# A change to a kernel

A Trainium2 kernel in Tile. Each change is traced through the code before it is run; then its result is given, and at the end why.

## The inputs

From the reference program:

~~~python
D_MODEL = 1024
BATCH = 1
SEQ = 256
DEPTH = 2
N_MIXERS = 4
N_HEADS = 4
HEAD_DIM = 64
MIX_WIDTH = N_HEADS * HEAD_DIM
D_FF = 2816
PLE_DIM = 256
NORM_EPS = 1e-6
NEG_BIG = -1e30
POS_BIG = 1e30
GATE_FLOOR = 1e-20
NSA_CMP_BLOCK = 32
NSA_CMP_STRIDE = 16
NSA_SEL_BLOCK = 64
NSA_TOP_N = 16
NSA_WINDOW = 512
NSA_Q_CHUNK = 64
NSA_CMP_HIDDEN = 128
NSA_WIDTHS = (MIX_WIDTH, HEAD_DIM, HEAD_DIM, HEAD_DIM, HEAD_DIM, HEAD_DIM, HEAD_DIM, 3 * N_HEADS)
HGRN_CHUNK = 32
HGRN_WIDTHS = (MIX_WIDTH, MIX_WIDTH, MIX_WIDTH, MIX_WIDTH)
RET_CHUNK = 64
RET_ROPE_BASE = 10000.0
RET_GN_EPS = 1e-5
RET_WIDTHS = (MIX_WIDTH, MIX_WIDTH, MIX_WIDTH, MIX_WIDTH)
RWKV_W_RANK = 64
RWKV_A_RANK = 64
RWKV_G_RANK = 128
RWKV_GN_EPS = 64e-5
RWKV_WIDTHS = (MIX_WIDTH, MIX_WIDTH, MIX_WIDTH, RWKV_W_RANK, RWKV_A_RANK, RWKV_G_RANK)
RWKV_IN = sum(RWKV_WIDTHS)
GROUP_WIDTHS = (sum(NSA_WIDTHS), sum(HGRN_WIDTHS), sum(RET_WIDTHS), RWKV_IN)
D_IN = sum(GROUP_WIDTHS)
~~~

The reference program's inputs, by name, type and shape:

~~~text
x: float32 [1, 256, 1024]
p: float32 [2, 1, 256, 256]
norm_mix: float32 [2, 1024]
w_in: float32 [2, 1024, 3724]
nsa_pos_k: float32 [2, 32, 64]
nsa_pos_v: float32 [2, 32, 64]
nsa_cmp_k1: float32 [2, 2048, 128]
nsa_cmp_k2: float32 [2, 128, 64]
nsa_cmp_v1: float32 [2, 2048, 128]
nsa_cmp_v2: float32 [2, 128, 64]
hgrn_lb_logits: float32 [2, 256]
hgrn_norm: float32 [2, 256]
ret_norm_g: float32 [2, 256]
ret_norm_b: float32 [2, 256]
rwkv_mu: float32 [2, 1024]
rwkv_w0: float32 [2, 256]
rwkv_w_up: float32 [2, 64, 256]
rwkv_a0: float32 [2, 256]
rwkv_a_up: float32 [2, 64, 256]
rwkv_g_up: float32 [2, 128, 256]
rwkv_k_k: float32 [2, 256]
rwkv_k_a: float32 [2, 256]
rwkv_r_k: float32 [2, 256]
rwkv_norm_g: float32 [2, 256]
rwkv_norm_b: float32 [2, 256]
w_branch: float32 [2, 4, 256, 1024]
w_gate: float32 [2, 4, 1024, 1024]
b_gate: float32 [2, 4, 1024]
w_out: float32 [2, 1024, 1024]
norm_ffn: float32 [2, 1024]
w_ffn_gate: float32 [2, 1024, 2816]
w_ffn_up: float32 [2, 1024, 2816]
w_ffn_down: float32 [2, 2816, 1024]
norm_ple: float32 [2, 1024]
w_ple_gate: float32 [2, 1024, 1024]
w_ple_proj: float32 [2, 256, 1024]
norm_final: float32 [1024]
~~~

## The kernel

This version passes the check below. Parts that the changes do not touch are left out, as marked.

~~~python
import contextlib
import math
import numpy as np
import concourse.bass as bass
import concourse.tile as tile
from concourse import mybir
import concourse._compat as _compat
def _quiet(msg, *args, **kwargs):
    kwargs.pop("level", None)
_compat.warn_once_per_call_stack = _quiet
_compat.log.warn_once_per_call_stack = _quiet
try:
    bass.log.warn_once_per_call_stack = _quiet
except Exception:
    pass
F32 = mybir.dt.float32
F32R = mybir.dt.float32r
BF = mybir.dt.bfloat16
I32 = mybir.dt.int32
AF = mybir.ActivationFunctionType
OP = mybir.AluOpType
AX = mybir.AxisListType
PS = bass.MemoryType.PSUM
P = 128
L = 2
T = 256
DM = 1024
DFF = 2816
NF = DFF // P
EPS = 1e-6
V_MIX, V_FFN, V_PLE, V_BG = 0, 8, 16, 24
V_HN, V_RG, V_RB, V_MU, V_W0, V_A0, V_KK, V_KA, V_RK, V_NG, V_NB, V_LB = 56, 58, 60, 62, 70, 72, 74, 76, 78, 80, 82, 84
V_NF = 88
NV = 96
S_VEC = 0
S_WAU, S_GUP, S_K2, S_V2, S_PK, S_PV = (NV + x for x in (0, 256, 512, 640, 704, 720))
NS = S_PV + 16
C_ID, C_COS, C_SIN, C_DEC = 0, 128, 384, 640
C_RM = C_DEC + 4 * 256
C_CM = C_RM + 256
C_SEL = C_CM + 32
C_BD = C_SEL + 2
C_CS = C_BD + 128
NC_ = C_CS + 32
C_XM = NC_
C_HM = C_XM + 384
C_CA = C_HM + 288
C_NM = C_CA + 32
NCALL = C_NM + 256
LEVELS = (1, 2, 4, 8, 16, 32)
QUADS = (1, 4, 16)
BUFS = {"A": 18, "B": 13, "U": 6, "T": 6, "Y0": 2, "Y1": 2, "Y2": 2, "Y3": 2, "M": 4}
WRAW, WSPL = 4, 3
PBUFS = {"pA": 2, "pB": 3, "mm": 3}
def shape_constants():
    c = np.zeros((P, NCALL), np.float32)
    a = np.arange(P)
    c[:, C_ID:C_ID + P] = np.eye(P)
    inv = 10000.0 ** (-np.arange(0, 64, 2, dtype=np.float64) / 64)
    ang = np.arange(T, dtype=np.float32)[None, :] * inv.astype(np.float32)[a % 32][:, None]
    c[:, C_COS:C_COS + T] = np.cos(ang.astype(np.float64))
    c[:, C_SIN:C_SIN + T] = np.sin(ang.astype(np.float64)) * np.where(a % 64 < 32, 1.0, -1.0)[:, None]
    lg = np.log(1.0 - np.exp2(-5.0 - np.arange(4, dtype=np.float64)))
    for h in range(4):
        for blk, (s0, t0) in enumerate(((0, 0), (0, P))):
            dp = (t0 + a)[None, :] - (s0 + a)[:, None]
            dec = np.where(dp >= 0, np.exp(np.maximum(dp, 0) * lg[h]), 0.0) * 0.125
            o = C_DEC + h * 256 + blk * P
            c[:, o:o + P] = dec
    s = (a % 64)[:, None]
    t = np.arange(64)[None, :]
    strict, incl = (s < t), (s <= t)
    c[:, C_RM:C_RM + 64] = strict
    c[:, C_RM + 64:C_RM + 128] = incl
    c[:, C_RM + 128:C_RM + 192] = incl
    c[:, C_RM + 192:C_RM + 256] = strict
    for i, m in enumerate(LEVELS):
        ok = (s // (2 * m) == t // (2 * m)) & (s % (2 * m) < m) & (t % (2 * m) >= m)
        c[:, C_XM + 64 * i:C_XM + 64 * (i + 1)] = ok
    sc = a % 64
    o = C_HM
    for m in QUADS:
        for b in range(16 // m):
            for n in (3, 2, 1):
                for w in range(n * m):
                    c[:, o] = (sc // (4 * m) == b) & (sc % (4 * m) // m == w // m)
                    o += 1
    c[:, C_NM:C_NM + P] = np.where(a[None, :] <= a[:, None], 0.0, -1e30)
    c[:, C_NM + P:C_NM + 2 * P] = c[:, C_NM:C_NM + P]
    for tc_ in range(2):
        n = np.arange(16)[None, :]
        ok = (n < 15) & (n * 16 + 31 <= (tc_ * P + a)[:, None])
        c[:, C_CA + 16 - 16 * tc_:C_CA + 32 - 16 * tc_] = np.where(ok, 0.0, -1e30)
        c[:, C_CM + 16 * tc_:C_CM + 16 * tc_ + 16] = ok
    c[:64, C_SEL] = 1.0
    c[64:, C_SEL + 1] = 1.0
    for q in range(4):
        for i in range(2):
            for n in range(15):
                c[32 * q + 16 * i + n, C_CS + 16 * i + n] = 1.0
                c[32 * q + 16 * i + 15, C_CS + 16 * i + n] = 1.0
    c[:64, C_BD:C_BD + 64] = 1.0
    c[64:, C_BD + 64:C_BD + 128] = 1.0
    return c
class Trunk:
    def __init__(self, nc, tc, ins, out):
        self.nc, self.tc, self.ins, self.out = nc, tc, ins, out
    def t(self, shape, tag, dt=F32, bufs=1):
        self.n += 1
        return self.act.tile(list(shape), dt, tag=tag, name=f"{tag}_{self.n}", bufs=bufs)
    def g(self, shape, stream=None, dt=F32):
        s = stream or self.stream
        return self.t(shape, s, dt, bufs=BUFS[s])
    def ps(self, shape, kind=None):
        kind = kind or "p" + self.stream
        self.n += 1
        return self.psp.tile(list(shape), F32, tag=kind, name=f"{kind}_{self.n}", bufs=PBUFS[kind])
    def run(self):
        tc = self.tc
        self.n = 0
        with (
            tc.tile_pool(name="const", bufs=1) as self.cst,
            tc.tile_pool(name="act", bufs=1) as self.act,
            tc.tile_pool(name="w", bufs=1) as self.wp,
            tc.tile_pool(name="ps", bufs=1, space=PS) as self.psp,
        ):
            self.body()
    @contextlib.contextmanager
    def lane(self, name, after=()):
        tc, p = self.tc, self.lanes
        tc.cur_priority = max([p[name]] + [p[a] for a in after])
        yield
        p[name] = tc.cur_priority
    def w_load(self, src, parts=1):
        nc = self.nc
        n = src.shape[-1]
        self.n += 1
        raw = self.wp.tile([P, 1024], F32, tag="wr", name=f"wr{self.n}", bufs=WRAW)
        hi = self.wp.tile([P, 1024], F32R, tag="wh", name=f"wh{self.n}", bufs=WSPL)
        lo = self.wp.tile([P, 1024], F32R, tag="wl", name=f"wl{self.n}", bufs=WSPL)
        self.wcount += 1
        e = nc.gpsimd if self.wcount % 4 == 3 else nc.vector
        if self.lo_plan:
            e = nc.gpsimd if self.lo_plan.pop(0) == "P" else nc.vector
        for i in range(0, n, n // parts):
            s = slice(i, i + n // parts)
            self.last_load = nc.sync.dma_start(raw[:, s], src[:, s])
            nc.scalar.activation(hi[:, s], raw[:, s], AF.Copy)
            e.tensor_sub(lo[:, s], raw[:, s], hi[:, s])
        return hi, lo
    def w_tiles(self, src, parts=1):
        tiles = []
        for g in src:
            hi, lo = self.w_load(g, parts)
            tiles += [(hi[:, i:i + P], lo[:, i:i + P]) for i in range(0, g.shape[-1], P)]
        return tiles
    def mm3(self, out, whi, wlo, xhi, xlo, start, stop):
        mm = self.nc.tensor.matmul
        mm(out, wlo, xhi, start=start, stop=False)
        mm(out, whi, xlo, start=False, stop=False)
        mm(out, whi, xhi, start=False, stop=stop)
    def mm2(self, out, w, x, start, stop):
        for q in (0, 64):
            self.nc.tensor.matmul(out[q:q + 64], w[:, q:q + 64], x, start=start, stop=stop, tile_position=(0, q),
                                  skip_group_check=True)
    def gemm_chunk(self, out, src, xs):
        k = 0
        for g in src:
            hi, lo = self.w_load(g)
            n = g.shape[-1] // P
            for i in range(n):
                s = slice(i * P, (i + 1) * P)
                self.mm3(out, hi[:, s], lo[:, s], xs[k][0], xs[k][1], k == 0, k == len(xs) - 1)
                k += 1
        assert k == len(xs)
    def gemm_pair(self, ps, srcs, xs, late=0):
        if not late:
            for c in range(2):
                self.gemm_chunk(ps[:, c], srcs[c], xs)
            return
        n = len(xs)
        w = [self.ahead.pop(0) if self.ahead else self.w_tiles(srcs[c]) for c in range(2)]
        for ks in (range(n - late), range(n - late, n)):
            for c in range(2):
                for k in ks:
                    hi, lo = w[c][k]
                    mm = self.nc.tensor.matmul
                    mm(ps[:, c], lo, xs[k][0], start=c == 0 and k == 0, stop=False, skip_group_check=True)
                    mm(ps[:, c], hi, xs[k][1], start=False, stop=False, skip_group_check=True)
                    mm(ps[:, c], hi, xs[k][0], start=False, stop=k == n - 1, skip_group_check=True)
    def pair(self, srcs, xs, late=0, kind="mm", split=False):
        if not split:
            ps = self.ps([P, 2, T], kind)
            self.gemm_pair(ps, srcs, xs, late)
            return [(0, ps)]
        parts = []
        for c, k in enumerate(("mm", "pA")):
            ps = self.ps([P, 1, T], k)
            self.gemm_chunk(ps[:, 0], srcs[c], xs)
            parts.append((c, ps))
        return parts
    def rsqrt(self, src, n, scale, add, mx=None):
        nc = self.nc
        x = self.t([P, n], f"rs_x{n}{self.stream}", bufs=2)
        if mx is None:
            nc.vector.tensor_scalar(x, src, scale, add, op0=OP.mult, op1=OP.add)
        else:
            nc.vector.tensor_scalar(x, src, mx, None, op0=OP.max)
        i = self.t([P, n], f"rs_i{n}{self.stream}", I32, bufs=2)
        nc.vector.tensor_scalar(i, x.bitcast(I32), -0.5, float(0x5F1FFFF9), op0=OP.mult, op1=OP.add)
        s = i.bitcast(F32)
        u = self.t([P, n], f"rs_u{n}{self.stream}", bufs=2)
        z = self.t([P, n], f"rs_z{n}{self.stream}", bufs=2)
        y = self.t([P, n], f"rs_y{n}{self.stream}", bufs=2)
        c = 0.703952253
        nc.vector.tensor_mul(u, x, s)
        nc.vector.tensor_mul(u, u, s)
        nc.vector.scalar_tensor_tensor(z, u, -2.38924456, s, op0=OP.add, op1=OP.mult)
        nc.vector.scalar_tensor_tensor(u, z, c * c, x, op0=OP.mult, op1=OP.mult)
        nc.vector.tensor_mul(u, u, z)
        nc.vector.tensor_scalar(z, z, -0.375 * c, None, op0=OP.mult)
        nc.vector.scalar_tensor_tensor(u, u, -10.0 / 3.0, u, op0=OP.add, op1=OP.mult)
        nc.vector.scalar_tensor_tensor(y, u, 5.0, z, op0=OP.add, op1=OP.mult)
        return y
    def h_done(self, ch, gcol, tag=None, first=False, part=None):
        nc = self.nc
        p, c = divmod(ch, 2)
        hc = self.h[:, ch]
        if gcol is not None:
            if c == 0:
                if tag is None:
                    self.xp[p] = (self.xh[:, ch:ch + 2, :], self.xl[:, ch:ch + 2, :])
                else:
                    self.xp[p] = (self.g([P, 2, T], tag[p], F32R), self.g([P, 2, T], tag[p], F32R))
            hi, lo = self.xp[p]
            nc.scalar.activation(hi[:, c], hc, AF.Copy, scale=gcol(ch))
            nc.vector.scalar_tensor_tensor(lo[:, c], hc, gcol(ch), hi[:, c], op0=OP.mult, op1=OP.subtract)
        if p < 3 and c == 0:
            return
        if (c == 0 or p < 3) and not (part and part.start):
            sq = self.sqr = self.g([P, 2, T], "B")
        sq = self.sqr
        if first:
            if c == 1:
                nc.gpsimd.tensor_mul(sq, self.h[:, ch - 1:ch + 1], self.h[:, ch - 1:ch + 1])
        elif p == 3:
            ts = part or slice(0, T)
            self.last_sq = nc.scalar.activation(sq[:, c, ts], hc[:, ts], AF.Square)
            if ts.stop < T:
                return
        else:
            nc.scalar.activation(sq, self.h[:, ch - 1:ch + 1], AF.Square)
        if p == 0:
            self.acc = sq
        elif p < 3 - (gcol is None):
            nc.gpsimd.tensor_add(self.acc, self.acc, sq)
        if p == 2:
            self.accs = [self.acc, sq] if gcol is None else [self.acc]
            for a in self.accs:
                nc.gpsimd.tensor_add(a[:, 0], a[:, 0], a[:, 1])
            self.accs = [a[:, 0] for a in self.accs]
        elif p == 3 and c == 1:
            self.accs += [sq[:, 0], sq[:, 1]]
            if gcol is not None:
                nc.gpsimd.tensor_add(sq[:, 0], sq[:, 0], sq[:, 1])
                self.accs.pop()
    def h_stat(self, last=False):
        nc = self.nc
        ps = self.ps([P, 512], "pB")
        n = len(self.accs)
        for i, a in enumerate(self.accs):
            for tc_ in range(2):
                nc.tensor.matmul(ps[:, tc_:tc_ + 1], a[:, tc_ * P:(tc_ + 1) * P], self.inv_dm,
                                 start=i == 0 and tc_ == 0, stop=i == n - 1, skip_group_check=True)
        self.rt = self.rsqrt(ps[:, 0:2], 2, 1.0, EPS)
        bc = self.ps([P, 512], "pB")
        for tc_ in range(2):
            nc.tensor.matmul(bc[:, tc_ * P:(tc_ + 1) * P], self.rt[:, tc_:tc_ + 1].to_broadcast([P, P]), self.ident,
                             start=True, stop=True)
        self.rstd_ps = bc[:, None, :T].to_broadcast([P, 2, T])
        if last:
            return
        self.rstd = self.t([P, T], "rstd")
        nc.scalar.activation(self.rstd, bc[:, :T], AF.Copy)
        self.rstd_b = self.rstd[:, None, :].to_broadcast([P, 2, T])
    def xs(self):
        return [(self.xp[k // 2][0][:, k % 2], self.xp[k // 2][1][:, k % 2]) for k in range(8)]
    def split(self, src, tag):
        hi = self.g([P, 2, T], tag, F32R)
        lo = self.g([P, 2, T], tag, F32R)
        self.nc.scalar.activation(hi, src, AF.Copy)
        self.nc.vector.tensor_sub(lo, src, hi)
        return [(hi[:, c], lo[:, c]) for c in range(2)]
    def in_pair(self, l, c0, late=0, kind="mm"):
        ps = self.ps([P, 2, T], kind)
        self.gemm_pair(ps, [[self.ins["w_fm"][l, c0 + c]] for c in range(2)], self.xs(), late)
        return ps
    def in_fm(self, l, c0):
        u = self.g([P, 2, T], "U")
        ps = self.in_pair(l, c0)
        self.nc.vector.tensor_mul(u, ps, self.rstd_b)
        return u
    def in_tm1(self, l):
        nc = self.nc
        ps = [self.ps([P, 512], "mm") for _ in range(2)]
        xs = self.xs()
        for g in range(4):
            hi, lo = self.w_load(self.ins["w_tm1"][l, g])
            for kk in range(2):
                k = 2 * g + kk
                s = slice(kk * 396, (kk + 1) * 396)
                for c in range(2):
                    ts = slice(c * P, (c + 1) * P)
                    self.mm3x(ps[c][:, :396], xs[k][0][:, ts], xs[k][1][:, ts], hi[:, s], lo[:, s], k == 0, k == 7)
        tm = self.t([P, 2, 396], "tm1")
# ... lines 316 to 318 left out
    def mm3x(self, out, xhi, xlo, whi, wlo, start, stop):
        mm = self.nc.tensor.matmul
        mm(out, xhi, wlo, start=start, stop=False)
        mm(out, xlo, whi, start=False, stop=False)
        mm(out, xhi, whi, start=False, stop=stop)
    def in_tm2(self, l):
        nc = self.nc
        ps = [self.ps([P, 512], "mm") for _ in range(2)]
        xs = self.xs()
        for g in range(2):
            hi, lo = self.w_load(self.ins["w_tm2"][l, g])
            for kk in range(4):
                k = 4 * g + kk
                s = slice(kk * 256, (kk + 1) * 256)
                for c in range(2):
                    ts = slice(c * P, (c + 1) * P)
                    self.mm3x(ps[c][:, :256], xs[k][0][:, ts], xs[k][1][:, ts], hi[:, s], lo[:, s], k == 0, k == 7)
        tm = self.t([P, 2, T], "tm2")
# ... lines 337 to 339 left out
    def head_norm(self, o, eps, center):
        nc = self.nc
        o4 = o.rearrange("p c (h e) -> p (c h) e", h=4)
        if center:
            s = self.t([P, 8], "ln_s" + self.stream, bufs=2)
            nc.vector.tensor_reduce(s, o4, axis=AX.X, op=OP.add)
            nc.vector.tensor_scalar(s, s, 1.0 / 64, None, op0=OP.mult)
            xc = self.g([P, 8, 64])
            nc.vector.tensor_sub(xc, o4, s[:, :, None].to_broadcast([P, 8, 64]))
        else:
            xc = o4
        sq = self.g([P, 8, 64])
        nc.scalar.activation(sq, xc, AF.Square)
        v = self.t([P, 8], "ln_v" + self.stream, bufs=2)
        nc.vector.tensor_reduce(v, sq, axis=AX.X, op=OP.add)
        r = self.rsqrt(v, 8, 1.0 / 64, eps)
        y = self.g([P, 2, T])
        nc.vector.tensor_mul(y.rearrange("p c (h e) -> p (c h) e", h=4), xc, r[:, :, None].to_broadcast([P, 8, 64]))
        return y
    def to_fm(self, y):
        ps = self.ps([P, 2, 2, P])
        for j in range(2):
            for c in range(2):
                self.nc.tensor.transpose(ps[:, j, c], y[:, c, j * P:(j + 1) * P], self.ident)
        return ps
    def silu2(self, z):
        nc = self.nc
        th = self.g([P, 2, T])
        nc.scalar.activation(th, z, AF.Tanh, scale=0.5)
        s = self.g([P, 2, T])
        nc.vector.scalar_tensor_tensor(s, th, 1.0, z, op0=OP.add, op1=OP.mult)
        return s
    def rwkv_in(self, l):
        nc = self.nc
        V = nc.vector
        v = lambda col: self.vec[l][:, col:col + 1]
        self.stream = "A"
        ums = []
        for p in (3, 1, 0, 2):
            u = self.g([P, 2, T + 1])
            nc.gpsimd.memset(u[:, :, 0:1], 0.0)
            ps = self.in_pair(l, 2 * p, 2 if p == 3 else 0, "pA" if p in (3, 1) else "mm")
            V.tensor_mul(u[:, :, 1:], ps, self.rstd_b)
            d = self.g([P, 2, T])
# ... lines 384 to 389 left out
    def rwkv(self, l, ums):
        nc = self.nc
        V = nc.vector
        v = lambda col: self.vec[l][:, col:col + 1]
        vh = lambda col: self.vech[l][:, col:col + 1]
        self.stream = "A"
        wg_, k_, r_, v_ = ums
        sm = self.sm[l]
        wl = self.g([P, T])
        nc.scalar.activation(wl[:64], wg_[:64, 0], AF.Tanh)
        sg = self.g([P, T])
        nc.scalar.activation(sg, wg_[:, 1], AF.Tanh, scale=0.5)
        V.tensor_scalar(sg, sg, 0.5, 0.5, op0=OP.mult, op1=OP.add)
        lw, ta, g_ = (self.g([P, 2, T]) for _ in range(3))
        zw = self.ps([P, 2, T])
        for j in range(2):
            nc.tensor.matmul(zw[:, j], sm[:64, S_WAU + j * P:S_WAU + (j + 1) * P], wl[:64], start=True, stop=True)
        for j in range(2):
            nc.scalar.activation(lw[:, j], zw[:, j], AF.Tanh, scale=0.5, bias=vh(V_W0 + j))
        za = self.ps([P, 2, T])
        for j in range(2):
            nc.tensor.matmul(za[:, j], sm[64:, S_WAU + j * P:S_WAU + (j + 1) * P], wg_[64:, 0], start=True, stop=True)
        for j in range(2):
            nc.scalar.activation(ta[:, j], za[:, j], AF.Tanh, scale=0.5, bias=vh(V_A0 + j))
        zg = self.ps([P, 2, T])
        for j in range(2):
            nc.tensor.matmul(zg[:, j], sm[:, S_GUP + j * P:S_GUP + (j + 1) * P], sg, start=True, stop=True)
        nc.scalar.activation(g_, zg, AF.Copy)
        cw = -0.5 * math.exp(-0.5)
        V.tensor_scalar(lw, lw, cw, cw, op0=OP.mult, op1=OP.add)
        b = self.g([P, 2, T])
        V.tensor_tensor_scan(b.rearrange("p j t -> p (j t)"), self.reset, lw.rearrange("p j t -> p (j t)"), 0.0,
                             op0=OP.mult, op1=OP.add)
        b4 = b.rearrange("p j (c t) -> p j c t", c=4)
        pt = self.g([P, 2, 4, 65])
        nc.gpsimd.memset(pt[:, :, :, 0:1], 1.0)
        for j in range(2):
            nc.scalar.activation(pt[:, j, :, 1:], b4[:, j], AF.Exp)
        ip = self.g([P, 2, T])
        nc.scalar.activation(ip, b, AF.Exp, scale=-1.0)
        sq = self.g([P, 2, T])
        for j in range(2):
            nc.scalar.activation(sq[:, j], k_[:, j], AF.Square, scale=v(V_KK + j))
        pk = self.ps([P, 512])
        for c in range(2):
            for j in range(2):
                nc.tensor.matmul(pk[:, 4 * c + 2 * j:4 * c + 2 * j + 2], sq[:, j, c * P:(c + 1) * P], self.hsel,
                                 start=True, stop=True)
        rn = self.rsqrt(pk[:, :8], 8, 1.0, 0.0, mx=1e-24)
        rb = self.ps([P, 2, T])
        for j in range(2):
            for c in range(2):
                for hp in range(2):
                    col = 4 * c + 2 * j + hp
                    nc.tensor.matmul(rb[hp * 64:hp * 64 + 64, j, c * P:(c + 1) * P],
                                     rn[:, col:col + 1].to_broadcast([P, 64]), self.ident,
                                     start=True, stop=True, tile_position=(0, hp * 64))
        kk = self.g([P, 2, T])
        m = self.g([P, 2, T])
        for j in range(2):
            V.scalar_tensor_tensor(kk[:, j], k_[:, j], v(V_KK + j), rb[:, j], op0=OP.mult, op1=OP.mult)
            V.tensor_scalar(m[:, j], ta[:, j], vh(V_KA + j), self.omka[l][:, j:j + 1], op0=OP.mult, op1=OP.add)
        kp = self.g([P, 2, T])
        nc.gpsimd.tensor_mul(kp, k_, m)
        b2 = self.g([P, 2, T])
        V.scalar_tensor_tensor(b2, ta, 1.0, kk, op0=OP.add, op1=OP.mult)
        bp = self.g([P, 2, T])
        for j in range(2):
            V.scalar_tensor_tensor(bp[:, j], r_[:, j], v(V_RK + j), kp[:, j], op0=OP.mult, op1=OP.mult)
        pb = self.ps([P, 2, T])
        nc.tensor.matmul(pb.rearrange("p j t -> p (j t)"), self.bd, bp.rearrange("p j t -> p (j t)"), start=True, stop=True)
        bon = self.g([P, 2, T])
        V.tensor_mul(bon, pb, v_)
        ar = [self.g([P, 2, 2, 2, 64]) for _ in range(2)]
        bk = [self.g([P, 2, 2, 2, 64]) for _ in range(2)]
        q4 = lambda x: x.rearrange("p j (c t) -> p j c t", c=4)
        for par in range(2):
            cs = slice(par, 4, 2)
            V.scalar_tensor_tensor(ar[par][:, :, :, par], q4(kk)[:, :, cs], -1.0, pt[:, :, cs, :64], op0=OP.mult, op1=OP.mult)
            V.tensor_mul(ar[par][:, :, :, 1 - par], q4(r_)[:, :, cs], pt[:, :, cs, 1:])
            V.scalar_tensor_tensor(bk[par][:, :, :, par], q4(b2)[:, :, cs], 0.5, q4(ip)[:, :, cs], op0=OP.mult, op1=OP.mult)
            nc.gpsimd.tensor_mul(bk[par][:, :, :, 1 - par], q4(kp)[:, :, cs], q4(ip)[:, :, cs])
        l1 = [self.g([P, 4, 128]) for _ in range(4)]
        bm = [self.g([P, 8, 64]) for _ in range(2)]
        for j in range(2):
            for hp in range(2):
                h = 2 * j + hp
                hr = slice(hp * 64, hp * 64 + 64)
                pa = self.ps([P, 4, 128])
                for c in range(4):
                    nc.tensor.matmul(pa[:, c], bk[c % 2][hr, j, c // 2].rearrange("p x t -> p (x t)"),
                                     ar[c % 2][hr, j, c // 2].rearrange("p x t -> p (x t)"), start=True, stop=True)
                for par in range(2):
                    br, kr = slice(par * 64, par * 64 + 64), slice(64 - par * 64, 128 - par * 64)
                    cs = slice(par, 4, 2)
                    mk = self.rmask[:, par * 128:(par + 1) * 128]
                    for x in range(2):
                        xc = slice((x ^ par) * 64, (x ^ par) * 64 + 64)
                        V.tensor_mul(bm[x][br, 2 * h:2 * h + 2], pa[br, cs, xc], mk[br, None, xc].to_broadcast([64, 2, 64]))
                    V.tensor_mul(l1[h][kr, cs], pa[kr, cs], mk[kr, None, :].to_broadcast([64, 2, 128]))
                    nc.scalar.activation(l1[h][br, cs], ar[par][hr, j].rearrange("p c x t -> p c (x t)"), AF.Copy)
        cd = bm[0]
        msk = lambda i: self.xmask[:, None, 64 * i:64 * i + 64].to_broadcast([P, 8, 64])
        f2 = lambda a: a.rearrange("p u t -> p (u t)")
        blocks = [(slice(64 * q, 64 * q + 64), un, (64 * q, 64 * q)) for un in range(8) for q in range(2)]
        xt = self.g([P, 8, 64])
        V.tensor_mul(xt, cd, msk(0))
        V.tensor_add(xt, xt, self.id64[:, None, :].to_broadcast([P, 8, 64]))
        x = self.g([P, 8, 64])
        V.transpose(f2(x), f2(xt))
        for i in range(1, 5):
# ... lines 501 to 503 left out
            for s, un, tp in blocks:
                nc.tensor.matmul(py[s, un], cm[s, un], x[s, un], start=True, stop=True, tile_position=tp)
            y = self.g([P, 8, 64])
            nc.scalar.activation(y, py, AF.Copy)
            pz = self.ps([P, 8, 64])
            for s, un, tp in blocks:
                nc.tensor.matmul(pz[s, un], xt[s, un], y[s, un], start=True, stop=True, tile_position=tp)
            xn = self.g([P, 8, 64])
            V.tensor_add(xn, pz, x)
            xtn = self.g([P, 8, 64])
            V.transpose(f2(xtn), f2(xn))
            x, xt = xn, xtn
        quads = [(q, un, slice(64 * q, 64 * q + 32), slice(64 * q + 32, 64 * q + 64)) for un in range(8) for q in range(2)]
        py = self.ps([P, 8, 32])
        for q, un, lo, up in quads:
            nc.tensor.matmul(py[up, un], cd[lo, un, 32:], x[lo, un, :32], start=True, stop=True,
                             tile_position=(64 * q, 64 * q + 32))
        y = self.g([P, 8, 32])
        nc.scalar.activation(y[32:64], py[32:64], AF.Copy)
        V.tensor_copy(y[96:], py[96:])
        pz = self.ps([P, 8, 32])
        for q, un, lo, up in quads:
            nc.tensor.matmul(pz[lo, un], y[up, un], xt[up, un, 32:], start=True, stop=True,
                             tile_position=(64 * q + 32, 64 * q))
        xf = xt
        nc.scalar.activation(xf[:32, :, 32:], pz[:32], AF.Copy)
# ... lines 530 to 534 left out
        for par in range(2):
            for cp in range(2):
                c = 2 * cp + par
                for j in range(2):
                    nc.tensor.matmul(pv[64 - par * 64:128 - par * 64, cp, j * P:(j + 1) * P],
                                     v_[:, j, c * 64:(c + 1) * 64], self.ident, start=True, stop=True,
                                     tile_position=(0, 64 - par * 64))
        for par in range(2):
            kr = slice(64 - par * 64, 128 - par * 64)
            nc.scalar.activation(r1[par][kr], pv[kr], AF.Copy)
            nc.scalar.activation(r2[par][kr], pv[kr], AF.Copy)
        bt = [self.g([P, 2, T]) for _ in range(2)]
        for cp in range(2):
            pt2 = self.ps([P, 2, T])
            for ci in range(2):
                for j in range(2):
                    nc.tensor.transpose(pt2[:, ci, j * P:(j + 1) * P],
                                        bk[ci][:, j, cp].rearrange("p x t -> p (x t)"), self.ident)
            nc.scalar.activation(bt[cp], pt2, AF.Copy)
        pc = self.t([P, 4, 4], "rw_pc")
        for hp in range(2):
# ... lines 556 to 559 left out
        for c in range(4):
            par, cp = c % 2, c // 2
            ar_, kr = slice(par * 64, par * 64 + 64), slice(64 - par * 64, 128 - par * 64)
            p1 = self.ps([P, 4, 64])
            for h in range(4):
# ... lines 565 to 568 left out
            for h in range(4):
                nc.tensor.matmul(p2[ar_, h], xf[ar_, 2 * h + cp], u0[ar_, h * 64:h * 64 + 64], start=True, stop=True,
                                 tile_position=(par * 64, par * 64))
            V.tensor_copy(r2[par][ar_, cp], p2[ar_].rearrange("p h e -> p (h e)"))
            if c < 3:
                p3 = self.ps([P, 4, 64])
                for h in range(4):
                    nc.tensor.matmul(p3[ar_, h], bt[cp][:, par, h * 64:h * 64 + 64], r2[par][:, cp, h * 64:h * 64 + 64],
                                     start=True, stop=True, tile_position=(0, par * 64))
                tmp = self.g([P, T])
                V.tensor_add(tmp[ar_], p3[ar_].rearrange("p h e -> p (h e)"), r1[par][ar_, cp])
# ... lines 580 to 599 left out
    def ret(self, l, tm, zs):
        nc = self.nc
        V = nc.vector
        self.stream = "B"
# ... lines 604 to 628 left out
    def tm_pv(self, sms, vt):
        mm = self.mm2
        po = self.ps([P, 2, T])
        for h in range(4):
            es = slice(h * 64, h * 64 + 64)
            a = sms[h]
            mm(po[:, 0, es], a[0], vt[:, 0, es], start=True, stop=True)
            mm(po[:, 1, es], a[1], vt[:, 0, es], start=True, stop=False)
            mm(po[:, 1, es], a[2], vt[:, 1, es], start=False, stop=True)
        return po
# ... lines 639 to 657 left out
    def hgrn(self, l, tm, zs):
        nc = self.nc
        V, G = nc.vector, nc.gpsimd
        self.stream = "B"
        fz, qz, gz = zs
        e = self.g([P, 2, T])
        V.tensor_scalar(e, fz, 0.0, None, op0=OP.min)
# ... lines 665 to 668 left out
        V.scalar_tensor_tensor(sg, sg, 1.0, e, op0=OP.add, op1=OP.mult)
# ... lines 670 to 679 left out
        V.scalar_tensor_tensor(q, th, 1.0, qz, op0=OP.add, op1=OP.mult)
        s2 = self.silu2(gz)
        cd = [self.g([P, 4, 64]) for hp in range(2)]
        at = [self.g([P, 2, 2, P]) for hp in range(2)]
        ato = self.g([P, 2, 2, P])
        for hp in range(2):
            G.memset(at[hp][64:, :, :, :64], 0.0)
        flat = lambda a: a.rearrange("p j t -> p (j t)")
        for hp in range(2):
# ... lines 689 to 729 left out
        for hp in range(2):
# ... lines 731 to 748 left out
        for hp in range(2):
# ... lines 750 to 756 left out
    def hgrn_blocks(self, hp, k, q, out):
        for jc in range(4):
            for x in range(2):
                ts = slice((jc % 2) * P + 64 * x, (jc % 2) * P + 64 * x + 64)
                self.nc.tensor.matmul(out[64 * x:64 * x + 64, jc], k[64 * hp:64 * hp + 64, jc // 2, ts], q(jc, x),
                                      start=True, stop=True, tile_position=(64 * hp, 64 * x))
    def nsa_in(self, l):
        nc = self.nc
        V = nc.vector
        sm = self.sm[l]
        rb = self.rstd
        lo, up = slice(0, 64), slice(64, 128)
        ps = self.in_pair(l, 16)
        kv = self.g([P, 16, 2, 16], "U")
        for i, src in ((0, lo), (1, up)):
# ... lines 772 to 779 left out
        for i, (src, dst) in enumerate(((lo, up), (up, lo))):
# ... lines 781 to 783 left out
        ps = self.in_pair(l, 14)
        V.scalar_tensor_tensor(q, ps, 0.125, self.rstd_b, op0=OP.mult, op1=OP.mult)
# ... lines 786 to 802 left out
    def nsa_hid(self, l, hz, ksw):
        nc = self.nc
        V = nc.vector
# ... lines 806 to 814 left out
        V.scalar_tensor_tensor(hid, th, 1.0, pt, op0=OP.add, op1=OP.mult)
# ... lines 816 to 821 left out
    def nsa(self, l, tm, vc, ksw, q):
        nc = self.nc
        self.stream = "B"
# ... lines 825 to 829 left out
        for step in "ssTsTpsTTp":
            if step == "s":
                es.append(self.nsa_scores(len(es), ksw, q))
            elif step == "T":
                ts.append(self.nsa_turn(*es[len(ts)]))
            else:
                j = len(ts) // 2 - 1
                po = self.nsa_pv(tm, vc, ts[2 * j:])
# ... lines 838 to 840 left out
    def nsa_scores(self, h, ksw, q):
        nc = self.nc
        V, G = nc.vector, nc.gpsimd
        mm = nc.tensor.matmul
        j, hr = h // 2, slice((h % 2) * 64, (h % 2) * 64 + 64)
        pa, pb = self.ps([P, 2, 2, P]), self.ps([P, 512])
        pf = pa.rearrange("p x b t -> p (x b t)")
# ... lines 848 to 853 left out
        mm(pf[:, 256:], self.identb, self.nmx[:, 32:], start=False, stop=True, skip_group_check=True)
        mx = self.t([P, 2, 3], "ns_mx", bufs=2)
        cs = (slice(0, 16), slice(272, 288))
        V.tensor_reduce(mx[:, 1, 1:3], pa.rearrange("p x b t -> p b x t"), axis=AX.XY, op=OP.max)
        V.tensor_reduce(mx[:, 0, 1:3], pb[:, 16:272].rearrange("p (b t) -> p b t", b=2), axis=AX.X, op=OP.max)
        for c in range(2):
            V.tensor_reduce(mx[:, c, 0:1], pb[:, cs[c]], axis=AX.X, op=OP.max)
        V.tensor_scalar(mx, mx, -1.0, None, op0=OP.mult)
        sums = self.t([P, 2, 3], "ns_sum", bufs=2)
        ea = self.g([P, 2, 2, P])
        eb = self.g([P, 288])
        for br in range(2):
            nc.scalar.activation(ea[:, :, br], pa[:, :, br], AF.Exp, bias=mx[:, 1, 1 + br:2 + br],
                                 accum_out=sums[:, 1, 1 + br:2 + br])
            s = slice(16 + br * P, 16 + (br + 1) * P)
            nc.scalar.activation(eb[:, s], pb[:, s], AF.Exp, bias=mx[:, 0, 1 + br:2 + br],
                                 accum_out=sums[:, 0, 1 + br:2 + br])
        for c in range(2):
            nc.scalar.activation(eb[:, cs[c]], pb[:, cs[c]], AF.Exp, bias=mx[:, c, 0:1], accum_out=sums[:, c, 0:1])
        cf = self.t([P, 2, 3], "ns_cf", bufs=2)
        V.reciprocal(cf, sums)
        V.tensor_mul(cf, cf, self.gt.rearrange("p c (b h) -> p c b h", b=3)[:, :, :, h])
        ec = self.ec[h % 2]
        for c in range(2):
            V.scalar_tensor_tensor(ec[:, c, :16], eb[:, cs[c]], cf[:, c, 0:1], self.cmul[:, 16 * c:16 * c + 16],
                                   op0=OP.mult, op1=OP.mult)
        G.tensor_mul(ea, ea, cf[:, 1, None, 1:3, None].to_broadcast([P, 2, 2, P]))
        e2 = eb[:, 16:272].rearrange("p (b t) -> p b t", b=2)
        G.tensor_mul(e2, e2, cf[:, 0, 1:3, None].to_broadcast([P, 2, P]))
        return ea, e2, ec
    def nsa_turn(self, ea, e2, ec):
        nc = self.nc
        p1, p2 = self.ps([P, 2, 2, P]), self.ps([P, 4, P])
        for br in range(2):
            nc.tensor.transpose(p1[:, br, 0], e2[:, br], self.ident)
            nc.tensor.transpose(p1[:, br, 1], ea[:, 0, br], self.ident)
        for br in range(2):
            nc.tensor.transpose(p2[:, br], ea[:, 1, br], self.ident)
        for c in range(2):
            nc.tensor.transpose(p2[:, 2 + c], ec[:, c], self.ident)
        ta = self.g([P, 2, 2, P])
        tb = self.g([P, 4, P])
# ... lines 896 to 898 left out
    def nsa_pv(self, tm, vc, ts):
        po = self.ps([P, T])
        steps = [(tm[:, 0, 0:64], lambda a, b: a[:, 0], 0), (tm[:, 0, 64:128], lambda a, b: a[:, 1], 0),
                 (vc, lambda a, b: b[:, 2:4].rearrange("p c t -> p (c t)"), 0),
                 (tm[:, 1, 0:64], lambda a, b: b[:, 0], P), (tm[:, 1, 64:128], lambda a, b: b[:, 1], P)]
        for i, (w, f, o) in enumerate(steps):
            for hp in range(2):
                self.nc.tensor.matmul(po[hp * 64:hp * 64 + 64, o:], w, f(*ts[hp]), start=i == 0, stop=i == 4,
                                      tile_position=(0, hp * 64), skip_group_check=True)
        return po
    def setup(self):
        nc, cst = self.nc, self.cst
        self.inv_dm = cst.tile([P, 1], F32, name="inv_dm")
        nc.vector.memset(self.inv_dm, 1.0 / DM)
        w = cst.tile([P, 1], F32, name="first")
        nc.scalar.activation(w, self.inv_dm, AF.Copy)
        z = cst.tile([P, P], BF, name="zeros")
        nc.vector.memset(z, 0.0)
        ps = self.ps([P, P], "mm")
        for _ in range(48):
            nc.tensor.matmul(ps, z, z, start=True, stop=True)
        self.c = c = cst.tile([P, NC_], F32, name="cst")
        self.h = cst.tile([P, 8, T], F32, name="h")
        self.sm = [cst.tile([P, NS], F32, name=f"sm{l}") for l in range(L)]
        nc.scalar.dma_start(self.sm[0][:, :NV], self.ins["small"][0][:, :NV])
        self.ahead = []
        for p in range(3):
            nc.sync.dma_start(self.h[:, 2 * p:2 * p + 2], self.ins["x"][:, 2 * p:2 * p + 2])
            if p == 0:
                self.ahead.append(self.w_tiles([self.ins["w_fm"][0, 6]], 2))
        nc.scalar.dma_start(c[:, :P], self.ins["consts"][:, :P])
        self.vec = [s[:, S_VEC:S_VEC + NV] for s in self.sm]
        self.xh = cst.tile([P, 8, T], F32R, name="xh")
        self.xl = cst.tile([P, 8, T], F32R, name="xl")
        self.ident = c[:, C_ID:C_ID + P]
    def setup_late(self):
        nc, cst, c = self.nc, self.cst, self.c
        with self.tc.issue_after(self.last_load.ins):
            nc.sync.dma_start(self.sm[0][:, NV:], self.ins["small"][0][:, NV:])
            nc.sync.dma_start(c[:, P:], self.ins["consts"][:, P:NC_])
            nc.sync.dma_start(self.sm[1], self.ins["small"][1])
        self.cos, self.sin = c[:, C_COS:C_COS + T], c[:, C_SIN:C_SIN + T]
        self.dec = c[:, C_DEC:C_DEC + 1024].rearrange("p (h b t) -> p h b t", h=4, b=2)
        self.rmask = c[:, C_RM:C_RM + 256]
        w = self.g([P, 384], "B")
        with self.tc.issue_after(self.last_load.ins):
            nc.sync.dma_start(w, self.ins["consts"][:, C_XM:C_XM + 384])
        self.xmask = cst.tile([P, 384], BF, name="xmask")
        nc.gpsimd.tensor_copy(self.xmask, w)
        self.hmask = cst.tile([P, 3, 96], mybir.dt.uint8, name="hmask")
        w = self.g([P, 288], "B")
        with self.tc.issue_after(self.last_load.ins):
            nc.sync.dma_start(w, self.ins["consts"][:, C_HM:C_HM + 288])
        nc.gpsimd.tensor_copy(self.hmask.rearrange("p i t -> p (i t)"), w)
        self.cmul = c[:, C_CM:C_CM + 32]
        self.hsel = c[:, C_SEL:C_SEL + 2]
        self.bd = c[:, C_BD:C_BD + P]
        self.csel = c[:, C_CS:C_CS + 32].rearrange("p (i n) -> p i n", i=2)
        self.id64 = cst.tile([P, 64], F32, name="id64")
        for q in range(2):
            nc.vector.tensor_copy(self.id64[64 * q:64 * q + 64], c[64 * q:64 * q + 64, C_ID + 64 * q:C_ID + 64 * q + 64])
        self.identb = cst.tile([P, P], BF, name="identb")
        nc.vector.tensor_copy(self.identb, self.ident)
        self.nmx = cst.tile([P, 288], BF, name="nmx")
        w = self.g([P, 288], "B")
        with self.tc.issue_after(self.last_load.ins):
            nc.sync.dma_start(w, self.ins["consts"][:, C_CA:C_CA + 288])
        nc.vector.tensor_copy(self.nmx, w)
        rs = cst.tile([P, 8, 64], BF, name="reset")
        nc.gpsimd.memset(rs, 1.0)
        nc.gpsimd.memset(rs[:, :, 0:1], 0.0)
        self.reset = rs.rearrange("p c t -> p (c t)")
        self.ec = [cst.tile([P, 2, P], F32, name=f"ec{i}") for i in range(2)]
        for e in self.ec:
            nc.gpsimd.memset(e, 0.0)
        self.vech, self.omka = [], []
        for l in range(L):
            vh = cst.tile([P, NV], F32, name=f"vech{l}")
            nc.vector.tensor_scalar(vh, self.vec[l], 0.5, None, op0=OP.mult)
            self.vech.append(vh)
            om = cst.tile([P, 2], F32, name=f"omka{l}")
            nc.vector.tensor_scalar(om, vh[:, V_KA:V_KA + 2], -1.0, 1.0, op0=OP.mult, op1=OP.add)
            self.omka.append(om)
        lg = self.vec[0][:, V_LB:V_LB + 4]
        w = cst.tile([P, 16], F32, name="lbw")
        mx, e, s, pr, lb, om = w[:, 0:2], w[:, 2:6], w[:, 6:8], w[:, 8:12], w[:, 12:16], cst.tile([P, 4], F32, name="omlb")
        nc.vector.tensor_max(mx, lg[:, 0:2], lg[:, 2:4])
        for l in range(L):
            nc.vector.tensor_sub(e[:, 2 * l:2 * l + 2], lg[:, 2 * l:2 * l + 2], mx)
        nc.scalar.activation(e, e, AF.Exp)
        nc.vector.tensor_add(s, e[:, 0:2], e[:, 2:4])
        nc.vector.reciprocal(s, s)
# ... lines 991 to 998 left out
    def body(self):
        self.wcount = 0
        self.lo_plan = []
        self.xp = [None] * 4
        self.stream = "B"
        self.lo_plan = list("VVVVP")
        self.setup()
        for p in range(4):
            for c in range(2):
                self.h_done(2 * p + c, lambda c: self.vec[0][:, V_MIX + c:V_MIX + c + 1], first=True)
            if p == 2:
                self.ahead.append(self.w_tiles([self.ins["w_fm"][0, 7]], 2))
# ... lines 1011 to 1019 left out
        for p in range(4):
            o = self.g([P, 2, T], "B")
            for cs in (slice(0, 1), slice(1, 2)) if p == 0 else (slice(0, 2),):
                self.nc.vector.tensor_mul(o[:, cs], hn[p][:, cs], self.rstd_ps[:, cs])
                self.nc.sync.dma_start(self.out[:, 2 * p + cs.start:2 * p + cs.stop], o[:, cs])
    def gates(self, l, m):
        ths = []
        for p in range(4):
            ps = self.ps([P, 2, T], "mm")
            self.gemm_pair(ps, [[self.ins["w_gate"][l, 8 * m + 2 * p + c]] for c in range(2)], self.xs())
            th = self.g([P, 2, T], "T")
            self.nc.vector.tensor_mul(th, ps, self.rstd_b)
            for c in range(2):
                col = V_BG + 8 * m + 2 * p + c
                self.nc.scalar.activation(th[:, c], th[:, c], AF.Tanh, scale=0.5, bias=self.vech[l][:, col:col + 1])
            ths.append(th)
        return ths
    def branch(self, l, m, ths, ys):
        V, merged = self.nc.vector, self.merged
        for half in range(2):
            hi, lo = self.w_load(self.ins["w_branch"][l, m, half])
            for pp in range(2):
                p = 2 * half + pp
                ps = self.ps([P, 2, T], "mm")
                for c in range(2):
                    for k in range(2):
                        s = slice(((2 * pp + c) * 2 + k) * P, ((2 * pp + c) * 2 + k + 1) * P)
                        self.mm3(ps[:, c], hi[:, s], lo[:, s], ys[k][0], ys[k][1], k == 0, k == 1)
                if merged[p] is None:
                    merged[p] = self.g([P, 2, T], "M")
                    V.scalar_tensor_tensor(merged[p], ths[p], 1.0, ps, op0=OP.add, op1=OP.mult)
                else:
                    V.scalar_tensor_tensor(ths[p], ths[p], 1.0, ps, op0=OP.add, op1=OP.mult)
                    self.nc.gpsimd.tensor_add(merged[p], merged[p], ths[p])
    def layer(self, l):
        nc = self.nc
        V, G = nc.vector, nc.gpsimd
        ins = self.ins
        v = lambda col: self.vec[l][:, col:col + 1]
        vh = lambda col: self.vech[l][:, col:col + 1]
        self.merged = [None] * 4
        lane = self.lane
# ... lines 1062 to 1149 left out
                    (G if ha[p] == 'P' else V).tensor_add(hc, dc, hc)
# ... lines 1151 to 1153 left out
    def residual(self, src, xs, gcol, tag=None):
        V = self.nc.vector
        for p in range(4):
            for c, ps in self.pair([src(2 * p + c) for c in range(2)], xs, 2 if p == 0 and len(xs) == 8 else 0, split=p == 3):
                n = ps.shape[1]
                hc = self.h[:, 2 * p + c:2 * p + c + n]
                V.scalar_tensor_tensor(hc, ps, 0.5, hc, op0=OP.mult, op1=OP.add)
                for i in range(n):
                    self.h_done(2 * p + c + i, gcol, tag)
        self.h_stat()
def _fm(w):
    k, n = w.shape
    return w.reshape(k // P, P, n // P, P).transpose(2, 1, 0, 3).reshape(n // P, P, k)
def _fm4(w):
    return w.reshape(2, P, 2, 4, P).transpose(2, 1, 3, 0, 4).reshape(2, P, 1024)
def _act(a):
    return a.T.reshape(-1, P, a.shape[0]).transpose(1, 0, 2)
def layouts(i):
    A = {k: np.asarray(v) for k, v in i.items()}
# ... lines 1173 to 1207 left out
        for col, n in ((S_PK, "nsa_pos_k"), (S_PV, "nsa_pos_v")):
# ... lines 1209 to 1213 left out
        for col, n in vcols:
# ... lines 1215 to 1221 left out
def kernel(**inputs):
# ... lines 1223 to 1227 left out
    for k, a in lay.items():
        arrays[f"in_{k}_dram"] = a
        aps[k] = nc.dram_tensor(f"in_{k}_dram", a.shape, mybir.dt.from_np(a.dtype), kind="ExternalInput").ap()
    out = nc.dram_tensor("out_0_dram", (P, 8, T), F32, kind="ExternalOutput").ap()
# ... lines 1232 to 1237 left out
~~~

## The check

Each version is built for the chip and then run in the instruction-level simulator with its race detector on. The run must end, and the outputs must be finite and agree with the reference within bounds. A version can fail by a data race, a semaphore race, a deadlock, NaN or inf, wrong values, a read of memory that it has not written, or a refusal by the build. The simulator fills memory that was never written with NaN and refuses most reads of bytes that still belong to an earlier tile. Tile gives a tile its slot at its first write; tiles of one tag take their slots in the order in which the code first writes them, while other ready work may be reordered; a deadlock over slots is found when the kernel is built. The race detector takes semaphore waits and drains, with what follows from them, as order. Queue order serves between TensorE's matmuls and transposes, except in the row-tile case below; on another engine it does not order a compute instruction's write after an earlier compute instruction's read, whatever the distance. It also counts as data races, when nothing orders them, two engines on one PSUM bank and 32-partition quadrant, reads included; two matmuls from different row tiles of one tiling mode into one bank and quadrant; and two Pool instructions in which different Q7 cores both read or both write the same 16 partitions, the cores being counted from each operand's start partition. A wait on an engine's compute instruction covers its earlier compute instructions. Most reads of SBUF or PSUM bytes last written under another tensor's name are refused, padding included.

## Change 1, to the kernel above

~~~diff
--- before.py
+++ after.py
@@ -39,7 +39,8 @@
 C_RM = C_DEC + 4 * 256
 C_CM = C_RM + 256
 C_SEL = C_CM + 32
-C_BD = C_SEL + 2
+C_SL = C_SEL + 32
+C_BD = C_SL + 128
 C_CS = C_BD + 128
 NC_ = C_CS + 32
 C_XM = NC_
@@ -94,6 +95,9 @@
         c[:, C_CM + 16 * tc_:C_CM + 16 * tc_ + 16] = ok
     c[:64, C_SEL] = 1.0
     c[64:, C_SEL + 1] = 1.0
+    for q in range(4):
+        c[32 * q, C_SL:C_SL + 64] = 1.0
+        c[32 * q + 1, C_SL + 64:C_SL + 128] = 1.0
     for q in range(4):
         for i in range(2):
             for n in range(15):
@@ -201,17 +205,14 @@
         return parts
     def rsqrt(self, src, n, scale, add, mx=None):
         nc = self.nc
-        x = self.t([P, n], f"rs_x{n}{self.stream}", bufs=2)
+        new = lambda tag, dt=F32: self.g([src.shape[0], n], dt=dt) if n > 8 else self.t([P, n], f"rs_{tag}{n}{self.stream}", dt, bufs=2)
+        x, i, u, z, y = new("x"), new("i", I32), new("u"), new("z"), new("y")
         if mx is None:
             nc.vector.tensor_scalar(x, src, scale, add, op0=OP.mult, op1=OP.add)
         else:
             nc.vector.tensor_scalar(x, src, mx, None, op0=OP.max)
-        i = self.t([P, n], f"rs_i{n}{self.stream}", I32, bufs=2)
         nc.vector.tensor_scalar(i, x.bitcast(I32), -0.5, float(0x5F1FFFF9), op0=OP.mult, op1=OP.add)
         s = i.bitcast(F32)
-        u = self.t([P, n], f"rs_u{n}{self.stream}", bufs=2)
-        z = self.t([P, n], f"rs_z{n}{self.stream}", bufs=2)
-        y = self.t([P, n], f"rs_y{n}{self.stream}", bufs=2)
         c = 0.703952253
         nc.vector.tensor_mul(u, x, s)
         nc.vector.tensor_mul(u, u, s)
@@ -430,24 +431,18 @@
         sq = self.g([P, 2, T])
         for j in range(2):
             nc.scalar.activation(sq[:, j], k_[:, j], AF.Square, scale=v(V_KK + j))
-        pk = self.ps([P, 512])
-        for c in range(2):
-            for j in range(2):
-                nc.tensor.matmul(pk[:, 4 * c + 2 * j:4 * c + 2 * j + 2], sq[:, j, c * P:(c + 1) * P], self.hsel,
-                                 start=True, stop=True)
-        rn = self.rsqrt(pk[:, :8], 8, 1.0, 0.0, mx=1e-24)
-        rb = self.ps([P, 2, T])
-        for j in range(2):
-            for c in range(2):
-                for hp in range(2):
-                    col = 4 * c + 2 * j + hp
-                    nc.tensor.matmul(rb[hp * 64:hp * 64 + 64, j, c * P:(c + 1) * P],
-                                     rn[:, col:col + 1].to_broadcast([P, 64]), self.ident,
-                                     start=True, stop=True, tile_position=(0, hp * 64))
+        pk = self.ps([64, T])
+        for j in range(2):
+            nc.tensor.matmul(pk[32 * j:32 * j + 32], self.hsel, sq[:, j], start=True, stop=True, tile_position=(0, 32 * j))
+        rn = self.rsqrt(pk, T, 1.0, 0.0, mx=1e-24)
+        rb = [self.ps([P, T]) for _ in range(2)]
+        for j in range(2):
+            nc.tensor.matmul(rb[j], self.sel[32 * j:32 * j + 32], rn[32 * j:32 * j + 32], start=True, stop=True,
+                             tile_position=(32 * j, 0))
         kk = self.g([P, 2, T])
         m = self.g([P, 2, T])
         for j in range(2):
-            V.scalar_tensor_tensor(kk[:, j], k_[:, j], v(V_KK + j), rb[:, j], op0=OP.mult, op1=OP.mult)
+            V.scalar_tensor_tensor(kk[:, j], k_[:, j], v(V_KK + j), rb[j], op0=OP.mult, op1=OP.mult)
             V.tensor_scalar(m[:, j], ta[:, j], vh(V_KA + j), self.omka[l][:, j:j + 1], op0=OP.mult, op1=OP.add)
         kp = self.g([P, 2, T])
         nc.gpsimd.tensor_mul(kp, k_, m)
@@ -951,7 +946,8 @@
             nc.sync.dma_start(w, self.ins["consts"][:, C_HM:C_HM + 288])
         nc.gpsimd.tensor_copy(self.hmask.rearrange("p i t -> p (i t)"), w)
         self.cmul = c[:, C_CM:C_CM + 32]
-        self.hsel = c[:, C_SEL:C_SEL + 2]
+        self.hsel = c[:, C_SEL:C_SEL + 32]
+        self.sel = c[:, C_SL:C_SL + P]
         self.bd = c[:, C_BD:C_BD + P]
         self.csel = c[:, C_CS:C_CS + 32].rearrange("p (i n) -> p i n", i=2)
         self.id64 = cst.tile([P, 64], F32, name="id64")
~~~

### Trace

1. Hunks in order.
- Constants: `C_SL = C_SEL + 32`, `C_BD = C_SL + 128`; every later column moves by 158; tile `c` grows.
- `shape_constants`: new selector columns at `C_SL`.
- `rsqrt`: for `n > 8` the five scratch tiles come from the stream tag (`self.g`), shape `[src.shape[0], n]`; otherwise the old tags.
- `rwkv`: `pk` becomes `[64, T]` in "pA", two matmuls at column tiles 0 and 32; `rsqrt` on 256 columns; `rb` becomes two "pA" tiles, matmuls from row tiles 0 and 32; the `kk` line reads `rb[j]`.
- `setup_late`: `hsel` is 32 columns wide; new view `self.sel`.

2. Constant layout. C_DEC 640, C_RM 1664, C_CM 1920, C_SEL 1952. New: C_SL 1984, C_BD 2112, C_CS 2240, NC_ 2272 (old 2114). Do the ranges overlap? `hsel` is 1952:1984, `sel` 1984:2112, `bd` 2112:2240; disjoint. Both lie inside `dma_start(c[:, P:], self.ins["consts"][:, P:NC_])`, so they are written under the name `cst` before use, zeros included, as the array starts from `np.zeros`. The printed DMAs use names, not numbers. `layouts` and `kernel` are partly left out. Growth is 158 × 4 = 632 bytes per partition; the SBUF total cannot be formed from the printed lines. The tags `rs_*8A` may remain if `head_norm` runs in stream A.

3. Small `rsqrt` calls. `h_stat` passes n = 2, `head_norm` n = 8; `n > 8` is false, so tags are `rs_x2…`, `rs_i…` as before, with I32 for `i`. The `tile()` calls moved ahead of the first instruction, but slots come at first write and the write order x, i, u, z, y is untouched. No difference.

4. `pk` matmuls. `sq[:, j]` is [128, 256]: partition = channel 128j + p, so heads 2j (p < 64) and 2j+1. lhsT = `hsel` [128, 32], K = 128, M = 32, N = 256. j = 0 writes `pk[0:32]`, tile (0, 0); j = 1 writes `pk[32:64]`, tile (0, 32), matching the output's start partition. Row 32j holds the sum of squares of head 2j, row 32j+1 that of head 2j+1, rows 32j+2..32j+31 hold 0. All 64 × 256 elements are written, 1 KiB per partition, one bank. Does the second `start=True` harm the first? The Trainium skill, "PSUM — Partial Sum Buffer", states that the clear covers bits only, on the quadrants written; quadrants 0 and 1 are distinct and nothing accumulates. The same page allows different column tiles in one bank. Both use row position 0. Both operands are fp32 in SBUF from partition 0.

5. `rsqrt(pk, 256, mx=1e-24)`. `src.shape[0]` = 64; x, i, u, z, y are [64, 256], 1 KiB each, under the size of tag A (2 × 257 × 4 bytes). `tensor_scalar(x, src, mx, None, op0=OP.max)` has one PSUM input and reads 64 written partitions. All later two-input ops start at partition 0. Can the zero rows give inf or NaN, which the second matmul would turn into NaN through 0 × inf? x = 1e-24, seed s about 1e12·O(1); u = x·s ≈ 1e-12, then O(1); z ≈ 1e12; u = z·c²·x ≈ 1e-12, times z is O(1); y ≈ 1e12. Every value is inside fp32 range, and 0 × 1e12 = 0. An I32 tile under tag A has the same 4-byte element; `s` is a bitcast of `i` itself, so the name matches.

6. `rb` matmuls. j = 0: lhsT `sel[0:32]` [32, 128], rhs `rn[0:32]` [32, 256], tile (0, 0). j = 1: `sel[32:64]`, `rn[32:64]`, tile (32, 0); both operands start at partition 32, matching the row position. `c[32*q, C_SL:C_SL+64] = 1` and `c[32*q+1, C_SL+64:C_SL+128] = 1` give `rb[j][m, t] = rn[32j, t]` for m < 64 and `rn[32j+1, t]` for m ≥ 64. The old code gave `rb[hp*64+m, j, c*128+t]` = rn of head 2j+hp at token c·128+t. These agree. Output [128, 256] is fully written.

7. Row-tile conflict? The two matmuls come from different row tiles and write all four quadrants. `rb = [self.ps([P, T]) for _ in range(2)]` makes two tiles, each padded to a bank. If both are live they sit in different banks; if they ever shared a slot, the second write would wait for the release after the `kk` read. Against `pk`: `rb[0]` depends on `rn`, which follows the VectorE read of `pk`, which waited on both `pk` matmuls; so reuse of that bank is ordered through semaphores. The next TensorE write, `pb`, takes a slot released after a VectorE read of `rb`.

8. "pA" slots, 2 buffers. Sequence: zg, pk, rb[0], rb[1], pb. `pk` is released after the first `rsqrt` instruction; `zg` after `activation(g_, zg, AF.Copy)`. rb[0] and rb[1] need two slots, freed by zg and pk, neither of which depends on rb. `pb` needs a slot freed by `kk[:, 0]`, which needs only rb[0] and an A slot. The `split` path also uses "pA" with "mm"; its place in `layer` is left out, and the count of simultaneously needed pA tiles here is at most 2.

9. Tag A slots, 18 buffers. Live at the first write of x: k_, r_, v_ (the tags of `ums` are in omitted lines 384 to 389; taken as A for the worst case), ta, g_, pt, ip = 7. wg_, wl, sg, lw and b have readers that all come earlier and do not depend on rsqrt. `sq` frees after the `pk` matmuls. Then x, i, u, z: 11, and y: at most 12. After y only `rn` remains: 8, with kk, m: 10, and `rn` frees after the rb matmuls. The old peak comes later (ar, bk, l1, bm) and the five new tiles are dead by then. 12 is below 18, even with a few leftovers from `rwkv_in`. First-write order follows code order, so no cycle forms.

10. Removed block. The eight N = 128 matmuls and four small ones carried no manual waits; Tile derives the dependencies sq → pk → x → y → rb → kk anew. `scalar_tensor_tensor(kk[:, j], k_[:, j], v(...), rb[j])` has one PSUM input, shapes [128, 256], and VectorE is the only reader of that bank.

11. Weighing. Values match the old normalisation, every read is of written bytes, padding rows stay finite, slots suffice. The riskiest new access is the row-tile matmul at `tile_position=(32 * j, 0)`, closed by the line that gives each j its own PSUM tile. Residual risk: the 632 extra bytes of SBUF against an unknown total. The forecast is a pass.

Verdict before the run: it passes the check (chance of passing: 82 in 100).

### Result

The version passed the check.

## Why change 1 passed

A near version failed with a data race:

~~~text
PsumBankConflict: PSUM bank conflict (core 0): PE WRITE(pA_59_572) and the earlier PE WRITE(pA_59_572) both use PSUM bank 6, partitions 0-31, and nothing orders them: the earlier instruction is PE instruction #482 and engine PE is only synchronized with PE instructions through #460. PSUM collision: two Tensor Engine matmuls from different row tiles (stationary operands at SBUF partitions 0 and 32, tiling mode 32x128) write the same PSUM bank quadrant (partitions 0-127 and 0-127) without ordering. The PE array runs different row tiles of one tiling mode concurrently; on trn2 this is NRT error 1004 (PSUM_COLLISION) at 4 or more fp32 columns per matmul and silently wrong sums at 1-2 columns.
[cut]
~~~

From that version to this one:

~~~diff
--- before.py
+++ after.py
@@ -206,5 +206,5 @@
     def rsqrt(self, src, n, scale, add, mx=None):
         nc = self.nc
-        new = lambda tag, dt=F32: self.g([P, n], dt=dt) if n > 8 else self.t([P, n], f"rs_{tag}{n}{self.stream}", dt, bufs=2)
+        new = lambda tag, dt=F32: self.g([src.shape[0], n], dt=dt) if n > 8 else self.t([P, n], f"rs_{tag}{n}{self.stream}", dt, bufs=2)
         x, i, u, z, y = new("x"), new("i", I32), new("u"), new("z"), new("y")
         if mx is None:
@@ -432,16 +432,16 @@
         for j in range(2):
             nc.scalar.activation(sq[:, j], k_[:, j], AF.Square, scale=v(V_KK + j))
-        pk = self.ps([P, P])
-        groups = [(32 * (2 * j + c), j, slice(c * P, (c + 1) * P)) for j in range(2) for c in range(2)]
-        for q, j, cs in groups:
-            nc.tensor.matmul(pk[q:q + 32], self.hsel, sq[:, j, cs], start=True, stop=True, tile_position=(0, q))
-        rn = self.rsqrt(pk, P, 1.0, 0.0, mx=1e-24)
-        rb = self.ps([P, 2, T])
-        for q, j, cs in groups:
-            nc.tensor.matmul(rb[:, j, cs], self.sel[q:q + 32], rn[q:q + 32], start=True, stop=True, tile_position=(q, 0))
+        pk = self.ps([64, T])
+        for j in range(2):
+            nc.tensor.matmul(pk[32 * j:32 * j + 32], self.hsel, sq[:, j], start=True, stop=True, tile_position=(0, 32 * j))
+        rn = self.rsqrt(pk, T, 1.0, 0.0, mx=1e-24)
+        rb = [self.ps([P, T]) for _ in range(2)]
+        for j in range(2):
+            nc.tensor.matmul(rb[j], self.sel[32 * j:32 * j + 32], rn[32 * j:32 * j + 32], start=True, stop=True,
+                             tile_position=(32 * j, 0))
         kk = self.g([P, 2, T])
         m = self.g([P, 2, T])
         for j in range(2):
-            V.scalar_tensor_tensor(kk[:, j], k_[:, j], v(V_KK + j), rb[:, j], op0=OP.mult, op1=OP.mult)
+            V.scalar_tensor_tensor(kk[:, j], k_[:, j], v(V_KK + j), rb[j], op0=OP.mult, op1=OP.mult)
             V.tensor_scalar(m[:, j], ta[:, j], vh(V_KA + j), self.omka[l][:, j:j + 1], op0=OP.mult, op1=OP.add)
         kp = self.g([P, 2, T])
~~~

The exposed place is the broadcast matmul into `rb`, the new TensorE write from different row tiles. The rule stands in the message, and the Trainium skill, "PSUM — Partial Sum Buffer", says the same. Matmuls from different row tiles of one tiling mode may run together, so they must not write one bank and quadrant unordered; queue order does not cover them.

The near version had `rb = self.ps([P, 2, T])`, which is 2 × 256 × 4 = 2048 bytes per partition, one bank. Its four matmuls used `tile_position=(q, 0)` with q = 0, 32, 64, 96, each writing partitions 0-127 at disjoint columns. The message names two writes to the same tile `pA_59_572` in bank 6, with stationary operands at partitions 0 and 32 and tiling mode 32x128. That fits the first two `rb` matmuls. The tile is `rb`: the only other matmuls that differ between the two versions are those into `pk`, which have K = 128, take their stationary operand from partition 0 and write only 32 partitions each.

This version keeps row tiles 0 and 32, but `rb = [self.ps([P, T]) for _ in range(2)]` gives each its own tile, and live PSUM tiles do not share a bank. The old code needed no such guard: `tile_position=(0, hp * 64)` used column tiles only. The passing version on a chip: not run.

The trace in hindsight. The forecast was right, and step 7 decided it: one PSUM tile per row tile. Step 10's count stands: eight `rb` matmuls with N = 128 and four `pk` matmuls with N = 2. Step 5 is false in giving the size of tag A as 2 × 257 × 4 = 2056 bytes: `pt`, of shape `[P, 2, 4, 65]`, takes 2080 bytes under the same tag; the 1 KiB scratch tiles fit either way. Step 9 rested on left-out lines for the tags of `ums`, and step 8 on the left-out placement of the `split` path in `layer`. The pass settles the SBUF doubt over 632 bytes and the slot counts for tags A and pA.

To carry over. When a change adds matmuls of one tiling mode whose `tile_position` rows differ, check that no two row tiles write one PSUM bank and quadrant unordered, for example by giving each its own PSUM tile as here; disjoint columns of one bank are not enough, while different column tiles may share a bank.
